# A change to a kernel

A Trainium2 kernel in raw Bass. Each change is traced through the code before it is run; then its result is given, and at the end why.

## The inputs

From the reference program:

~~~python
D_MODEL = 1024
BATCH = 1
SEQ = 256
DEPTH = 2
HEAD_DIM = 64
N_HEADS = D_MODEL // HEAD_DIM
D_FF = 4 * D_MODEL
DECAY_LORA = 64
AAA_LORA = 64
GATE_LORA = 160
N_SHIFT_MIX = 6
BLOCK_Q = 128
N_A_LAYERS = DEPTH // 2
N_B_LAYERS = DEPTH - N_A_LAYERS
NORM_EPS = 1e-6
GN_EPS = 64e-5
N_MIXERS = 2
NEG = -1e30
D_FF_2 = 4 * D_MODEL
RET_HEADS = 4
RET_DK = D_MODEL // RET_HEADS
RET_DV = 2 * RET_DK
RET_CHUNK = 128
RET_THETA = 10000.0
RET_IN = 2 * RET_HEADS * RET_DK + 2 * RET_HEADS * RET_DV
MOBA_HEADS = 8
MOBA_DH = D_MODEL // MOBA_HEADS
MOBA_BLOCK = 256
MOBA_TOPK = 3
MOBA_QCHUNK = 8
ROPE_THETA = 500000.0
ROPE_DIM = MOBA_DH // 4
MOBA_IN = 3 * MOBA_HEADS * MOBA_DH
_drawn_inputs = setup_inputs
def setup_inputs(seed=0):
    out = dict(first_inputs(seed))
    for name, value in second_inputs(seed + 1).items():
        if name != "x":
            out[name + "_2"] = value
    return out
def setup_inputs(seed=0):
    import zlib
    import numpy as np
    out = dict(_drawn_inputs(seed))
    spreads = {}
    factors = {'rwkv_w1': 8.0,
     'rwkv_w2': 8.0,
     'rwkv_a0': 2.977,
     'rwkv_a1': 3.052,
     'rwkv_a2': 3.171,
     'rwkv_k_k': 4.025,
     'rwkv_lnx_w': 2.787,
     'rwkv_lnx_b': 5.155,
     'kv_norm_g': 2.99,
     'k_norm_g': 5.84,
     'attn_norm_g': 5.918,
     'q_norm_g': 6.089,
     'ln_mlp_post_1_2': 2.787,
     'ln_mix_post_1_2': 2.904}
    for name, (base, spread) in spreads.items():
        noise = np.random.default_rng([zlib.crc32(name.encode()), seed]).standard_normal(out[name].shape)
        drawn = base * np.exp(spread * noise) if base else spread * noise
        out[name] = __import__('jax').numpy.asarray(drawn.astype(out[name].dtype))
    for name, factor in factors.items():
        out[name] = (out[name] * factor).astype(out[name].dtype)
    return out
~~~

## The kernel

This version passes the check below. Parts that the changes do not touch are left out, as marked.

~~~python
from contextlib import ExitStack
import numpy as np
import concourse.bass as bass
from concourse import mybir
F32 = mybir.dt.float32
F32R = mybir.dt.float32r
ACT = mybir.ActivationFunctionType
ALU = mybir.AluOpType
AXX = mybir.AxisListType.X
P = 128
D = 1024
T = 256
FF = 4096
MT = T // P
KT = D // P
RAW_RING, SPLIT_RING = 4, 2
UK, UN = 4, 512
NH = 16
HD = 64
# ... lines 20 to 123 left out
def build(nc, a, out):
    with ExitStack() as ctx:
        def sb(name, shape, dt=F32):
            return ctx.enter_context(nc.sbuf_tensor(name, shape, dt))
        def sem(name):
            return ctx.enter_context(nc.semaphore(name))
# ... lines 130 to 144 left out
        arena = sb("arena", [P, NA])
        psum = [ctx.enter_context(nc.psum_tensor(f"bank{i}", [P, 512], F32)) for i in range(8)]
        def at(off, *dims):
# ... lines 148 to 153 left out
            return v.rearrange(f"p ({' '.join(names)}) -> p {' '.join(names)}", **dict(zip(names, dims)))
# ... lines 155 to 182 left out
        rT, kT, V, G = at(14592, KT, T), at(16640, KT, T), at(18688, MT, D), at(20736, MT, D)
# ... lines 184 to 190 left out
        AR = at(4128, KT * 2, 2, P)
        BE = aT
        Y = at(0, MT, D)
        MB, X2, TI_, TT_ = (at(10496 + 1024 * i, 2, KT, HD) for i in range(4))
        PM = [at(1024, 2, KT, HD), at(8240, 2, KT, HD)]
        MBM = [[at(23296, 2, KT, HD), at(0, 2, KT, HD)], [at(1024, 2, KT, HD), at(9264, 2, KT, HD)]]
        M2 = [at(14592, 4, 3, P), raw[:, 2].rearrange("p k n -> p (k n)")[:, UN:4 * UN].rearrange(
# ... lines 198 to 202 left out
        SA = [at(22784 + 256 * l, 256) for l in range(2)]
        SR = [at(16128 + 256 * l, 256) for l in range(2)]
        S0 = at(23296, KT, P)
# ... lines 206 to 216 left out
        fO, fCAUSAL = at(22192, MT, D), at(7200, 384)
        rDEC, rCOS, rSIN = at(0, RET_H, T), at(1024, T), at(1280, T)
        rQ, rK = at(1536, RET_H, 2, T), at(7168, RET_H, 2, T)
        rV, rG = at(9216, MT, 2 * D), at(13312, MT, 2 * D)
        rA, rB = [at(17408 + 512 * i, 2, T) for i in range(2)], [at(18432 + 512 * i, 2, T) for i in range(2)]
        rPT = [at(o, 384) for o in (19456, 19840, 17408, 17792)]
        RET_BANK = [4, 6, 4, 6]
        POST = at(20224, 2, D)
        PTMP = at(22272, 2, MT, UN)
        mQ, mCOS, mSIN, mSWAP, mCAUSAL = at(0, KT, T), at(2048, T), at(2304, T), at(2560, ROPE), at(2592, 384)
        mTMP, mTMP2 = at(2976, 2, T), at(3488, 2, T)
        mK, mV = at(7168, KT, T), at(9216, MT, D)
        mRB = at(4000, T)
        mL, mE, mPT = at(11264, 2, 384), at(12032, 2, 384), at(12800, 2, 384)
        mO = at(13568, MT, D)
        raw_landed = [sem(f"raw_landed{i}") for i in range(RAW_RING)]
        hi_done, lo_done, unit_used = sem("hi_done"), sem("lo_done"), sem("unit_used")
        acc_read = {"act": sem("acc_read_act"), "dve": sem("acc_read_dve")}
        spread_in, odd_read = sem("spread_in"), sem("odd_read")
        x_in = [sem(f"x_in{i}") for i in range(4)]
        ident_in, const_in, vecs_in, lora_in = sem("ident_in"), sem("const_in"), sem("vecs_in"), sem("lora_in")
        lnrow_in, fox_in, ret_in, moba_in = sem("lnrow_in"), sem("fox_in"), sem("ret_in"), sem("moba_in")
        post_in, out_done = sem("post_in"), sem("out_done")
        ss_done, ms_done, sd_done, rstd_done, xn_ready = (sem(n) for n in (
            "ss_done", "ms_done", "sd_done", "rstd_done", "xn_ready"))
        xn_act = sem("xn_act")
        turned, turned_hi, turned_lo, hT_ready = sem("turned"), sem("turned_hi"), sem("turned_lo"), sem("hT_ready")
        residual, eps_ready = sem("residual"), sem("eps_ready")
        row_ready, half_done = sem("row_ready"), sem("half_done")
        first_columns = sem("first_columns")
        differences, rate_weighted = sem("differences"), sem("rate_weighted")
        pss_done, pms_done, psd_done, ptmp_done = (sem(n) for n in (
            "pss_done", "pms_done", "psd_done", "ptmp_done"))
        up_done, up_low, up_sum, square_done, h_hi, h_lo = (sem(n) for n in (
            "up_done", "up_low", "up_sum", "square_done", "h_hi", "h_lo"))
        dve_step, pool_step = sem("dve_step"), sem("pool_step")
        first_mixed, first_hi, first_lo, mixed, mix_hi, mix_lo, lora1, lora1_act, lora2, lora2_read = (sem(n) for n in (
            "first_mixed", "first_hi", "first_lo", "mixed", "mix_hi", "mix_lo", "lora1", "lora1_act", "lora2", "lora2_read"))
        lw_ready, centred, exps_ready, sq_ready, sums_ready, sums_ms, sums_sd, rn_ready, rn_spread, spread_read = (
            sem(n) for n in ("lw_ready", "centred", "exps_ready", "sq_ready", "sums_ready", "sums_ms", "sums_sd",
                             "rn_ready", "rn_spread", "spread_read"))
        bonus_prod, bonus_sum, bonus_read, prepared, rho_ready, scale_ready = (sem(n) for n in (
            "bonus_prod", "bonus_sum", "bonus_read", "prepared", "rho_ready", "scale_ready"))
        pair_prod, pair_masked, half_prod, half_ready, inv_prod, inv_doubled, step_prod, doubled = (sem(n) for n in (
            "pair_prod", "pair_masked", "half_prod", "half_ready", "inv_prod", "inv_doubled", "step_prod", "doubled"))
        first_masked, level_masked, bonus_copied, bonus_turned = (sem(n) for n in (
            "first_masked", "level_masked", "bonus_copied", "bonus_turned"))
        beta_prod, beta_ready, turn_prod, ti_ready, tt_ready, corner_prod, corner_ready, p1_prod, p1_ready, \
            t12_prod, t12_ready, t22_ready = (sem(n) for n in (
                "beta_prod", "beta_ready", "turn_prod", "ti_ready", "tt_ready", "corner_prod",
                "corner_ready", "p1_prod", "p1_ready", "t12_prod", "t12_ready", "t22_ready"))
        rhs_prod, rhs_ready, sa_prod, sa_ready, y_prod, y_ready, keys_turned, keys_ready, state_prod, \
            state_ready = (sem(n) for n in (
# ... lines 270 to 276 stand in the diff
            "wf_hi", "wf_lo", "f_prod", "f_z", "f_abs", "f_ln", "negc_ready", "zeroed", "bias_in"))
        logits, masked, maxed, expd, e_turned, pt_ready, av_prod, att_out = (sem(n) for n in (
            "logits", "masked", "maxed", "expd", "e_turned", "pt_ready", "av_prod", "att_out"))
        rope_swapped, rope_cos, roped = sem("rope_swapped"), sem("rope_cos"), sem("roped")
        rotated, scores, decayed, ret_prod, ret_ss, ret_ms, ret_sd, ret_out = (sem(n) for n in (
            "rotated", "scores", "decayed", "ret_prod", "ret_ss", "ret_ms", "ret_sd", "ret_out"))
        block = ctx.enter_context(nc.Block())
        def raw_full(u):
            return 16 * (u // RAW_RING + 1)
        @block.sync
        def _(sp):
            def load_unit(name, u, row):
                if u >= RAW_RING:
                    sp.wait_ge(lo_done, 2 * (u - RAW_RING + 1))
                sp.dma_start(raw[:, u % RAW_RING].rearrange("p k n -> p (k n)"), a["w_" + name][row])\
                    .then_inc(raw_landed[u % RAW_RING], 16)
            for q in range(4):
                m, f = q % 2, q // 2
                sp.dma_start(X[:, m, f * UN:(f + 1) * UN], a["x"][:, m, f * UN:(f + 1) * UN]).then_inc(x_in[q], 16)
            sp.dma_start(vecs[:, :, :].rearrange("p v k -> p (v k)"), a["vecs"]).then_inc(vecs_in, 16)
            sp.dma_start(ident[:, :], a["ident"]).then_inc(ident_in, 16)
            load_unit("k", 0, 0)
            load_unit("k", 1, 1)
            for n, dst in (("w1", w1s), ("a1", a1s)):
                sp.dma_start(dst.rearrange("p k n -> p (k n)"), a[n]).then_inc(lora_in, 16)
            load_unit("k", 2, 2)
            load_unit("k", 3, 3)
            sp.dma_start(g1s.rearrange("p k n -> p (k n)"), a["g1"]).then_inc(lora_in, 16)
            for n, dst in (("w2", w2s), ("a2", a2s)):
                for b in range(4):
                    cols, rows = slice(2 * b * P, 2 * (b + 1) * P), slice(b % 2 * LORA, (b % 2 + 1) * LORA)
                    sp.dma_start(dst[rows, cols], a[n][:, cols]).then_inc(lora_in, 16)
            sp.dma_start(g2a[:, :], a["g2a"]).then_inc(lora_in, 16)
            for b in range(4):
                cols = slice(b % 2 * UN, (b % 2 + 1) * UN)
                sp.dma_start(g2b[b * QUARTER:(b + 1) * QUARTER, cols], a["g2b"][:, cols]).then_inc(lora_in, 16)
            for n in CONST_KEEP[1:-1]:
                sp.dma_start(keep[n][:, :], a[n]).then_inc(const_in, 16)
            for name, kt, nn in GEMMS:
                if kt:
                    for i in range(nn * kt // UK):
                        u = U0[name] + i
                        if name == "rwo" and i == 2:
                            sp.wait_ge(y_prod, 8)
                        if name == "rwo" and i == 3:
                            sp.wait_ge(gate_ready, 4)
                        if u >= 4:
                            load_unit(name, u, (0, 2, 1, 3)[i] if name in BY_K else i)
                    continue
                for i in range(MLP_UNITS):
                    load_unit(name, U0[name] + i, i)
            for i in range(4):
                m, h = i // 2, i % 2
# ... lines 330 to 334 left out
        def _(act):
            done = [0]
            def hi_unit(u):
                act.wait_ge(raw_landed[u % RAW_RING], raw_full(u))
                for e in range(2):
                    ks = slice(e * UK // 2, (e + 1) * UK // 2)
# ... lines 341 to 360 left out
            def norm_first():
# ... lines 362 to 368 left out
                for f in range(2):
                    s = slice(f * UN, (f + 1) * UN)
# ... lines 371 to 538 left out
            read_chunk("v", 0, by_token_plain(V))
# ... lines 540 to 566 left out
            read_chunk("v", 1, by_token_plain(V))
# ... lines 568 to 601 left out
            for c in range(2):
                if c:
                    corner(1)
                else:
                    act.wait_ge(kappa_ready, 1)
                for i in range(5):
                    for f in range(2):
                        act.wait_ge(half_prod, 10 * c + 2 * i + f + 1)
                        act.activation(PM[c][:, f], psum[4 + f][:, :].rearrange("p (h s) -> p h s", h=KT), ACT.Copy)\
# ... lines 611 to 621 left out
                for f in range(2):
                    act.wait_ge(doubled, 10 * c + 8 + f + 1)
                    act.activation(PM[c][HD:P, f], TT_[HD:P, f], ACT.Copy).then_inc(t22_ready, 1)
                for f in range(2):
                    act.wait_ge(t12_prod, 2 * c + f + 1)
                    act.activation(PM[c][0:HD, f], psum[6 + f][0:HD, :].rearrange("p (h s) -> p h s", h=KT),
# ... lines 628 to 631 left out
                for g in range(4):
                    G_ = 4 * c + g
                    act.wait_ge(rhs_prod, G_ + 1)
                    act.activation(SR[g % 2], psum[4][:, 0:256], ACT.Copy, scale=-1.0).then_inc(rhs_ready, 1)
# ... lines 636 to 649 left out
                    act.activation(SA[g % 2], psum[4][:, 256:512], ACT.Copy).then_inc(sa_ready, 1)
# ... lines 651 to 787 left out
        def _(dve):
# ... lines 789 to 794 left out
            def lo_unit(u):
                for e in range(2):
                    ks = slice(e * UK // 2, (e + 1) * UK // 2)
# ... lines 798 to 825 left out
            def norm_first():
# ... lines 827 to 830 left out
                for f in range(2):
                    s = slice(f * UN, (f + 1) * UN)
# ... lines 833 to 900 left out
            def post_norm(i, ue, bank0, row):
# ... lines 902 to 917 left out
                for m in range(MT):
# ... lines 919 to 921 left out
                    if m and i < 3:
# ... lines 923 to 925 left out
                        for h, signal in enumerate((first_columns, residual)):
                            s = slice(h * T, (h + 1) * T)
# ... lines 928 to 945 left out
            def head_means(i, scale, eps):
                r, bank = (rn, 2) if i == 0 else (frn, 4)
                dve.wait_ge(sums_ready, i + 1)
                dve.tensor_scalar(r, psum[bank][:, 0:T], scale, eps, ALU.mult, ALU.add).then_inc(sums_ms, 1)
# ... lines 950 to 1002 left out
            def mix_to_lo(j, order, half):
                dve.wait_ge(mix_hi, j)
                s = slice(half * KT, (half + 1) * KT)
                dve.tensor_tensor(XL[:, s], XM[order % 2], XH[:, s].bitcast(F32), ALU.subtract).then_inc(mix_lo, 1)
            def first_to_lo(b):
                dve.wait_ge(first_hi, b + 1)
                s = slice(2 * b, 2 * b + 2)
                dve.tensor_tensor(XL[:, s], XM[0][:, s], XH[:, s].bitcast(F32), ALU.subtract).then_inc(first_lo, 1)
            for b in range(4):
                s = slice(2 * b, 2 * b + 2)
# ... lines 1013 to 1077 left out
            dve.tensor_tensor(AR[:, :, 0], kk16, E1[:, :, 0:P], ALU.mult).then_inc(prepared, 1)
# ... lines 1079 to 1091 left out
            def prepare(c):
# ... lines 1093 to 1099 left out
                for f in range(2):
                    dve.wait_ge(ti_ready, 2 * c + f + 1)
                    dve.transpose(TT_[:, f], TI_[:, f]).then_inc(tt_ready, 1)
            def level(c, i, work):
                for f in range(2):
                    n = 10 * c + 2 * i + f
                    rows = slice(0, P if i < 4 else HD)
                    dve.wait_ge(inv_prod, n + 1)
                    dve.tensor_tensor(TI_[rows, f], TI_[rows, f], bank8(6 + f)[rows], ALU.subtract).then_inc(inv_doubled, 1)
                    if i < 4:
                        dve.wait_ge(inv_doubled, n + 1)
                        dve.transpose(TT_[:, f], TI_[:, f]).then_inc(doubled, 1)
                    else:
                        dve.wait_ge(step_prod, 2 * c + f + 1)
                        dve.tensor_tensor(TT_[:, f], TT_[:, f], bank8(f), ALU.subtract).then_inc(doubled, 1)
                work(i)
            def pair_mask(c, g):
# ... lines 1117 to 1119 left out
                if c == 0 and g < 2:
                    dve.wait_ge(cleared, g + 1)
                for h in range(4):
                    dve.wait_ge(pair_prod, 4 * G_ + h + 1)
                    b = psum[h][:, 0:3 * P].rearrange("p (b t) -> p b t", b=3)
                    for rows, ts in ((slice(0, HD), slice(0, HD)), (slice(0, P), slice(HD, P))):
                        ins = dve.tensor_tensor(M2[g % 2][rows, h, :, ts], b[rows, :, ts], pm[rows, :, ts], ALU.mult)
                    ins.then_inc(pair_masked, 1)
            def state(g):
                dve.wait_ge(state_prod, g + 1)
                for pp in range(2):
                    p = 2 * g + pp
                    dve.scalar_tensor_tensor(S0[:, p], psum[7][:, pp * P:(pp + 1) * P], state_scale[:, p:p + 1],
                                             keep["head_blocks"][:, :], ALU.mult, ALU.mult).then_inc(state_ready, 1)
            def group_norm(r, part):
# ... lines 1135 to 1151 left out
                elif part == 4:
                    dve.wait_ge(gate_ready, r + 1)
                    step(dve.tensor_tensor(y2, y2, G[:, r // 2, (r % 2) * UN:(r % 2 + 1) * UN], ALU.mult))
                else:
                    v = W[:, (r % 2) * UN:(r % 2 + 1) * UN] if r >= 2 else V[:, 0, r * UN:(r + 1) * UN]
                    dve.tensor_tensor(y2, y2, v, ALU.add)\
                        .then_inc(y_done, 1)
            def first_work(i):
                for q in {0: (0,), 4: (1,)}.get(i, ()):
                    dve.wait_ge(acc_read["act"], READ_COUNT[CHUNK0["r"] + q][1])
                    s = slice(q * KT, (q + 1) * KT)
                    dve.tensor_tensor(AR[:, s, 1], r16[:, s], E1[:, s, 1:LW], ALU.mult).then_inc(rho_ready, 1)
                if i == 4:
                    dve.wait_ge(rho_ready, 2)
                    dve.wait_ge(kappa_ready, 1)
                    dve.wait_ge(lo_done, 2 * (U0["rwo"]))
                    for p in range(KT):
                        ins = dve.scalar_tensor_tensor(BONUS[:, p].rearrange("p (c t) -> p c t", c=2),
                                                       AR[:, 2 * p:2 * p + 2, 1], gain("r_k", p),
# ... lines 1171 to 1178 left out
            dve.wait_ge(kappa_ready, 1)
# ... lines 1180 to 1226 left out
            def normed_keys(b):
                dve.wait_ge(rn_spread, 4 + b + 1)
                for f in range(2):
                    s = slice(f * HD, (f + 1) * HD)
                    ins = dve.tensor_tensor(fKP[s, 2 * b + f:NH:8], bank_kt(4 + b)[s], fK[s, b:KT:4], ALU.mult)
                ins.then_inc(spread_read, 1)
            def normed_queries(f, b):
                dve.wait_ge(rn_spread, 8 + b + 1)
                s = slice(f * HD, (f + 1) * HD)
# ... lines 1236 to 1365 left out
            def rope(i, name, src, b):
                s = slice(2 * b, 2 * b + 2)
# ... lines 1368 to 1378 left out
                    read_scaled(name, src, n)
                lo_upto(U0[after] + 3)
                rope(i, name, src, 0)
                rope(i, name, src, 1)
                lo_upto(U0[after] + 4)
                rope(i, name, src, 2)
                rope(i, name, src, 3)
            lo_upto(U0["mo"] + 1)
            attention(NH, MOBA_H, MOBA_D ** -0.5, mL, mCAUSAL, MOBA_D, mO, "mo")
            post_norm(2, U0["mo"] + 4, 0, 0)
            turn_lo("mlp3", (0, 1))
            lo_upto(U0["mlp3"] + 2)
            turn_lo("mlp3", (2, 3))
            mlp(3, None)
            post_norm(3, U0["mlp3"] + MLP_UNITS, 2, 1)
        @block.gpsimd
        def _(pool):
            pool.wait_ge(const_in, 16 * (len(CONST_KEEP) - 2))
            pool.wait_ge(sums_ready, 1)
            pool.dma_start(SPREAD0.rearrange("p k f -> p (k f)"), a["head_spread"]).then_inc(spread_in, 16)
            pool.wait_ge(prepared, 4)
            pool.wait_ge(exps_ready, 2)
            pool.tensor_tensor(k16, k16, E2[:, :, 1:LW], ALU.mult).then_inc(kappa_ready, 1)
            def level_masks(c):
                masks = keep["scan_masks"][:, :].rearrange("p (i s) -> p i s", s=HD)
                pool.wait_ge(ti_ready, 2 * c + 2)
                for i in range(1, 5):
                    for f in range(2):
                        pool.wait_ge(beta_ready, 2 * c + f + 1)
                        if i >= 2:
                            pool.wait_ge(half_prod, 10 * c + 2 * (i - 2) + f + 1)
                        pool.tensor_tensor(MBM[c][i % 2][:, f], MB[:, f], masks[:, 2 + i:3 + i].broadcast_to((P, KT, HD)),
                                           ALU.mult).then_inc(level_masked, 1)
            def gate(r):
                c, cols, n = r // 2, slice((r % 2) * UN, (r % 2 + 1) * UN), 3 * r
                v, gt = V[:, c, cols], G[:, c, cols]
                w = W[:, cols] if c else v
                bs = bonus[:, c * NH + (r % 2) * 8:c * NH + (r % 2) * 8 + 8]
                if c == 0:
                    pool.wait_ge(y_prod, 2 * r + 2)
                    pool.wait_ge(state_prod, 2 * r + 2)
                else:
                    pool.wait_ge(half_prod, 18)
                pool.tensor_tensor(w.rearrange("p (h d) -> p h d", h=8), v.rearrange("p (h d) -> p h d", h=8),
                                   bs.unsqueeze(2).broadcast_to((P, 8, HD)), ALU.mult).then_inc(pool_step, 1)
                pool.wait_ge(pool_step, n + 1)
                pool.tensor_tensor(w, w, LNROW[:, 1, cols], ALU.add).then_inc(pool_step, 1)
                pool.wait_ge(pool_step, n + 2)
                pool.tensor_tensor(w, w, gt, ALU.mult).then_inc(pool_step, 1)
                pool.wait_ge(pool_step, n + 3)
                pool.tensor_tensor(gt, gt, LNROW[:, 0, cols], ALU.mult).then_inc(gate_ready, 1)
            pool.wait_ge(kappa_ready, 1)
            level_masks(0)
# ... lines 1432 to 1440 stand in the diff
            gate(0)
# ... lines 1442 to 1447 stand in the diff
            pool.dma_start(fCAUSAL, a["causal"]).then_inc(fox_in, 16)
            pool.dma_start(SPREAD.rearrange("p k f -> p (k f)"), a["head_spread"]).then_inc(spread_in, 16)
            pool.memset(fKP, 0.0).then_inc(zeroed, 1)
            pool.wait_ge(zeroed, 1)
            pool.wait_ge(negc_ready, 1)
            for f in range(2):
                pool.dma_start(fKP[HD * (1 - f):HD * (1 - f) + 1, f:NH:2, :], negc[8 * f:8 * f + 8, :])\
                    .then_inc(bias_in, 16)
            for f in (1, 0):
                if f:
                    pool.wait_ge(sums_ready, 3)
                else:
                    pool.wait_ge(odd_read, 4)
                pool.dma_start(fQ2[f][HD * (1 - f):HD * (1 - f) + 1].rearrange("p k t -> p (k t)"), a["ones_row"])\
                    .then_inc(bias_in, 16)
            pool.wait_ge(h_lo, 8 * MLP_STEPS)
            for n, dst in (("ret_decay", at(0, RET_H * T)), ("ret_cos", rCOS), ("ret_sin", rSIN)):
                pool.dma_start(dst, a[n]).then_inc(ret_in, 16)
            for i in range(2):
                pool.dma_start(POST[:, i], a[ROWS[2 + i]].partition_broadcast(P)).then_inc(post_in, 16)
            pool.wait_ge(h_lo, 12 * MLP_STEPS)
            for n, dst, k in (("rope_cos", mCOS, ROPE), ("rope_sin", mSIN, ROPE), ("rope_swap", mSWAP, P),
                              ("causal", mCAUSAL, P)):
                pool.dma_start(dst[0:k], a[n]).then_inc(moba_in, 16)
            pool.wait_ge(residual, 24)
            for i in range(2):
                pool.dma_start(POST[:, i], a[ROWS[4 + i]].partition_broadcast(P)).then_inc(post_in, 16)
        @block.tensor
        def _(pe):
            def turn(name, src, banks=None):
                i = TI[name]
                kt = TURNS[i][2]
                for b in banks or range(kt // 2):
                    if name == "reo" and b in (2, 3):
                        pe.wait_ge(turned_lo, SPLIT0[i] + b - 1)
                    if name == "reo" and b in (6, 7):
                        pe.wait_ge(turned_lo, SPLIT0[i] + b - 3)
                    for j in range(2):
                        for m in range(MT):
                            k = 2 * b + j
                            ins = pe.transpose(psum[turn_bank(name, b)][:, j * T + m * P:j * T + (m + 1) * P],
                                               src[:, m, k * P:(k + 1) * P], ident[:, :])
                    ins.then_inc(turned, 1)
            def turn_first():
                for f in range(2):
                    pe.wait_ge(xn_ready, f + 1)
                    pe.wait_ge(xn_act, f + 1)
                    turn("rwkv", XN, (2 * f, 2 * f + 1))
            def feed(name, f):
                pe.wait_ge(residual, RESIDUALS[name] - 2 * (1 - f))
                turn(name, X, (2 * f, 2 * f + 1))
            def feed_by_rows(name):
                for m in range(MT):
# ... lines 1501 to 1514 left out
            def spread_row(col, bank, c0, rows):
                for m in range(MT):
                    ins = pe.matmul(psum[bank][0:rows, c0 + m * P:c0 + (m + 1) * P],
# ... lines 1518 to 1537 left out
            def chunk(name, n, form, half=0, kts=KT, ready=None, by_rows=False, mids=(), parts=None):
# ... lines 1539 to 1542 left out
                for kg in range(kts // UK):
# ... lines 1544 to 1548 left out
                    for k in range(UK):
# ... lines 1550 to 1570 left out
                        if form == "token":
                            for m in range(MT):
                                ins = passes(psum[(g % 2) * 2 + m][:, :], (XH, XL), (whi, wlo),
                                             (slice(None), x, slice(m * P, (m + 1) * P)),
                                             (slice(None), s, k), first, last)
                        else:
                            for f in range(UK):
                                o = psum[(g % 2) * 2 + f // 2][:, (f % 2) * T:(f % 2 + 1) * T]
                                ins = passes(o, (whi, wlo), (XH, XL),
                                             (slice(None), s, k, slice(f * P, (f + 1) * P)),
                                             (slice(None), x), first and f % 2 == 0, last and f % 2 == 1)
                        if k % 2:
                            ins.then_inc(unit_used, 1)
                    if by_rows and kg == kts // UK - 1:
                        pe.wait_ge(lo_done, 2 * u + 2)
                        for m in range(MT):
                            for k in range(UK):
                                x = (half * KT + kg * UK + k) % (2 * KT)
                                ins = passes(psum[(g % 2) * 2 + m][:, :], (XH, XL), (whi, wlo),
                                             (slice(None), x, slice(m * P, (m + 1) * P)),
                                             (slice(None), s, k), False, k == UK - 1)
# ... lines 1592 to 1598 left out
            def mlp(i, after):
                b, name, t0 = U0[f"mlp{i}"], f"mlp{i}", 4 * MLP_STEPS * i
                def up(u, j, kg):
                    for k2 in range(0, UK, 2):
                        kt = kg * UK + k2
                        pe.wait_ge(lo_done, 2 * u + k2 // 2 + 1)
                        if j == 0 and kt == 0 and i >= 2:
# ... lines 1606 to 1608 left out
                            for bank, wh, wl, e in w:
                                if e == 0:
                                    pe.matmul(bank[:, 0:T], wh, XH[:, 0], start=True, stop=False)
                                pe.matmul(bank[:, 0:T], wl, XH[:, e], start=False, stop=False)
                            pe.wait_ge(turned_lo, SPLIT0[TI[name]] + 1)
                            for bank, wh, _, e in w:
                                if e == 0:
                                    pe.matmul(bank[:, T:2 * T], wh, XL[:, 0], start=False, stop=False)
                                else:
                                    ins = pe.matmul(bank[:, :], wh, XHL[:, 1].rearrange("p h t -> p (h t)"),
# ... lines 1619 to 1623 left out
                        for f in range(UK):
                            t = 4 * j + f
                            bank = psum[up_bank(t)]
# ... lines 1627 to 1630 left out
                            cols = slice(f * P, (f + 1) * P)
                            for e in range(2):
                                pe.matmul(bank[:, :], whi[:, u % SPLIT_RING, k2 + e, cols],
                                          XHL[:, kt + e].rearrange("p h t -> p (h t)"), start=(kt + e == 0), stop=False)
                            for e in range(2):
                                ins = pe.matmul(bank[:, 0:T], wlo[:, u % SPLIT_RING, k2 + e, cols], XH[:, kt + e],
# ... lines 1637 to 1641 left out
                def down(u, n, j):
# ... lines 1643 to 1646 left out
                    for q in range(UK * MT):
# ... lines 1648 to 1652 left out
                        ins = passes(psum[2 + 2 * n + m][:, :], (XH, XL), (whi, wlo),
                                     (slice(None), KT + 4 * (j % 2) + k, slice(m * P, (m + 1) * P)),
                                     (slice(None), u % SPLIT_RING, k), j == 0 and k == 0, end and k == UK - 1)
# ... lines 1656 to 1682 left out
            def head_spread(i, r):
                pe.wait_ge(rn_ready, i + 1)
                pe.wait_ge(spread_in, 16 if i == 0 else 32)
                for p in range(KT):
                    q, j = p // 4, p % 4
                    rows = slice(32 * j, 32 * j + 32)
# ... lines 1689 to 1760 left out
            def low_rank(q, w2, t1):
                for half in range(2):
# ... lines 1763 to 1766 left out
                    for j in range(2):
                        for e in range(2):
                            b = 2 * half + e
                            p, rows = 2 * b + j, slice(e * LORA, (e + 1) * LORA)
# ... lines 1771 to 1786 left out
            def gates():
# ... lines 1788 to 1792 left out
                for b in range(4):
                    m, n, rows = b // 2, b % 2, slice(b * QUARTER, (b + 1) * QUARTER)
# ... lines 1795 to 1798 left out
            def half_tiles(c, f, blk):
                rows, ts = slice(f * HD, (f + 1) * HD), slice(c * P + blk * HD, c * P + (blk + 1) * HD)
                return rows, ts, slice(blk * HD, (blk + 1) * HD)
            def prepare(c):
# ... lines 1803 to 1808 left out
                for turned_ in range(2):
# ... lines 1810 to 1812 left out
                    for p in range(KT):
                        for f, blk in ((0, 0), (1, 1), (0, 1), (1, 0)):
                            rows, ts, cols = half_tiles(c, f, blk)
                            o = psum[4 + 2 * turned_ + f][cols, p * HD:(p + 1) * HD]
                            be, kap = BE[rows, p, ts], AR[rows, 2 * p + c, 0, cols]
                            ins = pe.matmul(o, kap if turned_ else be, be if turned_ else kap, start=(p == 0),
                                            stop=(p == KT - 1))
                            if p == KT - 1 and (f, blk) in ((0, 1), (1, 0)):
                                ins.then_inc(turn_prod if turned_ else beta_prod, 1)
                if c == 0:
                    pe.wait_ge(acc_read["act"], READ_COUNT[CHUNK0["r"]][1])
                if c:
                    pe.wait_ge(pair_masked, 16)
                for p in range(KT):
                    for f in range(2):
                        rows, ts, _ = half_tiles(c, f, 0)
                        ins = pe.matmul(psum[f][0:HD, p * HD:(p + 1) * HD], BE[rows, p, ts], AR[rows, 2 * p + c, 0, HD:P],
                                        start=(p == 0), stop=(p == KT - 1))
                        if p == KT - 1:
                            ins.then_inc(corner_prod, 1)
            def r_tiles():
                g = CHUNK0["r"] + 1
                pe.wait_ge(acc_read["act"], READ_COUNT[g - 2][1])
                for kt in range(KT):
                    u, k = U0["r"] + 2 + kt // UK, kt % UK
                    pe.wait_ge(lo_done, 2 * u + k // 2 + 1)
                    for f in range(UK):
                        o = psum[2 + f // 2][:, (f % 2) * T:(f % 2 + 1) * T]
                        ins = passes(o, (whi, wlo), (XH, XL),
                                     (slice(None), u % SPLIT_RING, k, slice(f * P, (f + 1) * P)), (slice(None), kt),
                                     kt == 0 and f % 2 == 0, kt == KT - 1 and f % 2 == 1)
                    if k % 2:
                        ins.then_inc(unit_used, 1)
                    yield kt
            prepare(0)
            r_second = r_tiles()
            for _ in range(3):
                next(r_second)
            def both(bank, w, x, f, blocks=2):
                for p in range(KT):
                    for blk in range(blocks):
                        rows = slice(blk * HD, (blk + 1) * HD)
                        ins = pe.matmul(psum[bank][rows, p * HD:(p + 1) * HD], w[rows, f, p], x[rows, f, p],
                                        start=(p == 0), stop=(p == KT - 1))
                return ins
            def pair_products(c, g):
                G_ = 4 * c + g
                if g:
                    pe.wait_ge(pair_masked, 4 * G_)
                for pp in range(2):
                    p = 2 * g + pp
                    for s, src in enumerate((kT, BE)):
                        for f in range(2):
                            rows = slice(f * HD, (f + 1) * HD)
                            b = psum[2 * pp + f]
                            w = src[rows, p, c * P:(c + 1) * P]
                            if s == 0:
                                pe.matmul(b[:, 0:2 * P], w, AR[rows, 2 * p + c], start=True, stop=False)
# ... lines 1871 to 1881 stand in the diff
                for i in range(5):
                    for f in range(2):
                        n = 10 * c + 2 * i + f
                        if i == 0:
                            pe.wait_ge(ti_ready, 2 * c + f + 1)
                            pe.wait_ge(first_masked, 2 * c + f + 1)
                            pe.wait_ge(corner_ready, 2 * c + f + 1)
                            pe.wait_ge(beta_ready, 2 * c + f + 1)
                        else:
                            pe.wait_ge(inv_doubled, n - 1)
                            pe.wait_ge(level_masked, 8 * c + 2 * (i - 1) + f + 1)
                        both(4 + f, MBM[c][i % 2], TI_, f).then_inc(half_prod, 1)
                    if c == 0 and i < 4:
                        next(r_second)
                    for f in range(2):
                        n = 10 * c + 2 * i + f
                        pe.wait_ge(half_ready, n + 1)
                        if i:
                            pe.wait_ge(doubled, n - 1)
                        else:
                            pe.wait_ge(tt_ready, 2 * c + f + 1)
                        both(6 + f, TT_, PM[c], f, 2 if i < 4 else 1).then_inc(inv_prod, 1)
                        if i == 4:
                            both(f, PM[c], TT_, f).then_inc(step_prod, 1)
                    if c == 0 and i == 0:
                        next(r_second)
                for f in range(2):
                    pe.wait_ge(inv_doubled, 10 * c + 8 + f + 1)
                    for p in range(KT):
                        ins = pe.matmul(psum[4 + f][HD:P, p * HD:(p + 1) * HD], X2[0:HD, f, p], TI_[0:HD, f, p],
                                        start=(p == 0), stop=(p == KT - 1))
                    ins.then_inc(p1_prod, 1)
                for f in range(2):
                    pe.wait_ge(doubled, 10 * c + 8 + f + 1)
                    pe.wait_ge(p1_ready, 2 * c + f + 1)
                    for p in range(KT):
                        ins = pe.matmul(psum[6 + f][0:HD, p * HD:(p + 1) * HD], X2[HD:P, f, p], TT_[HD:P, f, p],
                                        start=(p == 0), stop=(p == KT - 1))
                    ins.then_inc(t12_prod, 1)
                if c == 0:
                    pe.wait_ge(kappa_ready, 1)
                    pe.wait_ge(rho_ready, 1)
                    pe.wait_ge(acc_read["act"], READ_COUNT[CHUNK0["r"] + 1][1])
                pair_products(c, 0)
                pe.wait_ge(t12_ready, 2 * c + 2)
                pe.wait_ge(t22_ready, 2 * c + 2)
                if c == 0:
                    pe.wait_ge(bonus_prod, 1)
                    for p in range(KT):
                        q, j = p // 4, p % 4
                        ins = pe.matmul(psum[7][32 * j:32 * j + 32, 0:T], keep["head_window"][:, 14 - 2 * q:46 - 2 * q],
                                        BONUS[:, p], start=(q == 0), stop=(q == 1))
                    ins.then_inc(bonus_sum, 1)
                    pe.wait_ge(rho_ready, 2)
                for g in range(4):
                    G_ = 4 * c + g
                    if G_:
                        pe.wait_ge(sa_ready, G_)
                    if c:
                        pe.wait_ge(state_ready, 2 * g + 2)
                        carried(c, g, 4, 0)
# ... lines 1943 to 1950 stand in the diff
                        for q in range(2):
                            ins = pe.transpose(psum[7][:, T + q * P:T + (q + 1) * P], rn[:, q * P:(q + 1) * P], ident[:, :])
                        ins.then_inc(bonus_turned, 1)
                    if g < 3:
                        pair_products(c, g + 1)
                    if c == 0:
                        if g:
                            pe.wait_ge(keys_ready, g)
                        for s, src in enumerate((BE, kT)):
                            for pp in range(2):
                                k = (2 * s + pp) * P
# ... lines 1962 to 1975 stand in the diff
                    if c:
# ... lines 1977 to 1988 stand in the diff
                        if g == 0:
                            pe.wait_ge(bonus_read, 2)
                        else:
                            pe.wait_ge(state_ready, 2 * g)
                        for pp in range(2):
                            o = psum[7][:, pp * P:(pp + 1) * P]
                            pe.matmul(o, KB[:, pp], SA[g % 2][:, pp * P:(pp + 1) * P], start=(pp == 0), stop=False)
                            ins = pe.matmul(o, KB[:, 2 + pp], V[:, 0, (2 * g + pp) * P:(2 * g + pp + 1) * P],
                                            start=False, stop=(pp == 1))
                        ins.then_inc(state_prod, 1)
            pe.wait_ge(y_done, 3)
            turn("rwo", Y, (0, 1))
            def both_columns(name, ready, ahead, after=None):
                for kg in range(2):
                    for n in range(2):
                        g, u = CHUNK0[name] + n, U0[name] + 2 * kg + n
                        if kg == 0:
                            pe.wait_ge(acc_read["act"], READ_COUNT[g - 2][1])
                        by_rows = after is None and kg == 1 and n == 1
                        if kg == 0 and n == 0:
                            for b in range(2):
                                pe.wait_ge(lo_done, 2 * u + b + 1)
                                pe.wait_ge(turned_hi, SPLIT0[TI[name]] + b + 1)
                                for k in (2 * b, 2 * b + 1):
                                    for m in range(MT):
                                        o, x = psum[(g % 2) * 2 + m][:, :], XH[:, k, m * P:(m + 1) * P]
                                        pe.matmul(o, x, whi[:, u % SPLIT_RING, k], start=(k == 0), stop=False)
                                        pe.matmul(o, x, wlo[:, u % SPLIT_RING, k], start=False, stop=False)
                                pe.wait_ge(turned_lo, SPLIT0[TI[name]] + b + 1)
                                for k in (2 * b, 2 * b + 1):
                                    for m in range(MT):
                                        ins = pe.matmul(psum[(g % 2) * 2 + m][:, :], XL[:, k, m * P:(m + 1) * P],
                                                        whi[:, u % SPLIT_RING, k], start=False, stop=False)
                                ins.then_inc(unit_used, 1)
                            continue
                        for q in range(UK * MT):
                            k, m = (q % UK, q // UK) if by_rows else (q // MT, q % MT)
                            kt = kg * UK + k
                            if m == 0 and k % 2 == 0:
                                pe.wait_ge(lo_done, 2 * u + k // 2 + 1)
                            if n == 0 and m == 0 and k % 2 == 0:
                                ready(kt // 2)
                            if n == 1 and kt == 1 and m == 0:
                                ahead()
                            if n == 1 and kt == 7 and m == 0 and after:
                                feed(after, 0)
                            ins = passes(psum[(g % 2) * 2 + m][:, :], (XH, XL), (whi, wlo),
                                         (slice(None), kt, slice(m * P, (m + 1) * P)), (slice(None), u % SPLIT_RING, k),
                                         kt == 0, kt == KT - 1)
                            if by_rows and q == UK - 1:
                                ins.then_inc(half_done, 1)
                            if not by_rows and m and k % 2:
# ... lines 2041 to 2053 left out
            def query_sums_and_forget():
# ... lines 2055 to 2058 left out
                for k in range(KT):
                    cols = slice(k * NH, (k + 1) * NH)
# ... lines 2061 to 2229 left out
~~~

## The check

Each version is built for the chip and then run in the instruction-level simulator with its race detector on. The run must end, and the outputs must be finite and agree with the reference within bounds. A version can fail by a data race, a semaphore race, a deadlock, NaN or inf, wrong values, a read of memory that it has not written, or a refusal by the build. The simulator fills memory that was never written with NaN and refuses most reads of bytes that still belong to an earlier tile.

## Change 1, to the kernel above

~~~diff
--- before.py
+++ after.py
@@ -270,7 +270,7 @@
                 "rhs_prod", "rhs_ready", "sa_prod", "sa_ready", "y_prod", "y_ready",
                 "keys_turned", "keys_ready", "state_prod", "state_ready"))
         rest_ready, rate_ready = sem("rest_ready"), sem("rate_ready")
-        kappa_ready, cleared = sem("kappa_ready"), sem("cleared")
+        kappa_ready, cleared, tail_zeroed = sem("kappa_ready"), sem("cleared"), sem("tail_zeroed")
         y_centred, y_squared, gn_ms, gn_sd, y_done, gate_ready = (sem(n) for n in (
             "y_centred", "y_squared", "gn_ms", "gn_sd", "y_done", "gate_ready"))
         wf_hi, wf_lo, f_prod, f_z, f_abs, f_ln, negc_ready, zeroed, bias_in = (sem(n) for n in (
@@ -1432,9 +1432,13 @@
             pool.wait_ge(level_masked, 8)
             pool.wait_ge(rho_ready, 2)
             pool.memset(M2[0][HD:P, :, :, 0:HD].rearrange("p h b t -> p (h b) t"), 0.0).then_inc(cleared, 1)
+            def zero_tail(c):
+                pool.wait_ge(t22_ready, 2 * c + 2)
+                pool.memset(TT_[HD:P].rearrange("p f h s -> p (f h s)"), 0.0).then_inc(tail_zeroed, 1)
             pool.wait_ge(lo_done, 2 * (U0["rwo"]))
             for i in range(2):
                 pool.dma_start(LNROW[:, i], a[ROWS[i]].partition_broadcast(P)).then_inc(lnrow_in, 16)
+            zero_tail(0)
             pool.wait_ge(bonus_sum, 1)
             pool.memset(M2[1][HD:P, :, :, 0:HD].rearrange("p h b t -> p (h b) t"), 0.0).then_inc(cleared, 1)
             pool.wait_ge(lnrow_in, 32)
@@ -1442,6 +1446,7 @@
             level_masks(1)
             for r in range(1, 4):
                 gate(r)
+            zero_tail(1)
             pool.wait_ge(h_lo, 4 * MLP_STEPS)
             pool.dma_start(wf.rearrange("p k n -> p (k n)"), a["wf"]).then_inc(fox_in, 16)
             pool.dma_start(fbias[0:NH, :], a["f_bias"]).then_inc(fox_in, 16)
@@ -1871,11 +1876,13 @@
                             else:
                                 pe.matmul(b[:, 2 * P:3 * P], w, AR[rows, 2 * p + c, 1], start=False, stop=True)\
                                     .then_inc(pair_prod, 1)
+            TOKEN_HALVES = (slice(0, HD), slice(HD, P))
             def carried(c, g, bank, which):
                 for pp in range(2):
                     p = 2 * g + pp
-                    pe.matmul(psum[bank][:, pp * P:(pp + 1) * P], AR[:, 2 * p + c, which], S0[:, p],
-                              start=(pp == 0), stop=False)
+                    for t in TOKEN_HALVES:
+                        pe.matmul(psum[bank][t, pp * P:(pp + 1) * P], AR[:, 2 * p + c, which, t], S0[:, p],
+                                  start=(pp == 0), stop=False)
             for c in range(2):
                 if c:
                     prepare(1)
@@ -1943,8 +1950,9 @@
                     for h in range(4):
                         hd = (4 * g + h) * HD
                         pe.wait_ge(pair_masked, 4 * G_ + h + 1)
-                        ins = pe.matmul(psum[4][:, h * HD:(h + 1) * HD], M2[g % 2][:, h, 0], V[:, c, hd:hd + HD],
-                                        start=(c == 0 and h == 0), stop=(h == 3))
+                        for t in TOKEN_HALVES:
+                            ins = pe.matmul(psum[4][t, h * HD:(h + 1) * HD], M2[g % 2][:, h, 0, t], V[:, c, hd:hd + HD],
+                                            start=(c == 0 and h == 0), stop=(h == 3))
                     ins.then_inc(rhs_prod, 1)
                     if c == 0 and g == 0:
                         pe.wait_ge(bonus_copied, 1)
@@ -1962,14 +1970,13 @@
                                 ins = pe.transpose(psum[6][:, k:k + P], src[:, 2 * g + pp, 0:P], ident[:, :])
                         ins.then_inc(keys_turned, 1)
                     pe.wait_ge(rhs_ready, G_ + 1)
+                    if g == 0:
+                        pe.wait_ge(tail_zeroed, c + 1)
                     for h in range(4):
                         p, f = 2 * g + h // 2, h % 2
-                        pe.matmul(psum[4][0:HD, 256 + h * HD:256 + (h + 1) * HD], TT_[0:HD, f, p],
-                                  SR[g % 2][0:HD, h * HD:(h + 1) * HD], start=(h == 0), stop=(h == 3))
-                    for h in range(4):
-                        p, f = 2 * g + h // 2, h % 2
-                        ins = pe.matmul(psum[4][HD:P, 256 + h * HD:256 + (h + 1) * HD], PM[c][:, f, p],
-                                        SR[g % 2][:, h * HD:(h + 1) * HD], start=(h == 0), stop=(h == 3))
+                        for t, w in zip(TOKEN_HALVES, (TT_, PM[c])):
+                            ins = pe.matmul(psum[4][t, 256 + h * HD:256 + (h + 1) * HD], w[:, f, p],
+                                            SR[g % 2][:, h * HD:(h + 1) * HD], start=(h == 0), stop=(h == 3))
                     ins.then_inc(sa_prod, 1)
                     if G_:
                         pe.wait_ge(y_ready, G_)
@@ -1977,12 +1984,14 @@
                         carried(c, g, 5, 1)
                     for h in range(4):
                         hd = (4 * g + h) * HD
-                        pe.matmul(psum[5][:, h * HD:(h + 1) * HD], M2[g % 2][:, h, 1], V[:, c, hd:hd + HD],
-                                  start=(c == 0 and h == 0), stop=False)
+                        for t in TOKEN_HALVES:
+                            pe.matmul(psum[5][t, h * HD:(h + 1) * HD], M2[g % 2][:, h, 1, t], V[:, c, hd:hd + HD],
+                                      start=(c == 0 and h == 0), stop=False)
                     pe.wait_ge(sa_ready, G_ + 1)
                     for h in range(4):
-                        ins = pe.matmul(psum[5][:, h * HD:(h + 1) * HD], M2[g % 2][:, h, 2],
-                                        SA[g % 2][:, h * HD:(h + 1) * HD], start=False, stop=(h == 3))
+                        for t in TOKEN_HALVES:
+                            ins = pe.matmul(psum[5][t, h * HD:(h + 1) * HD], M2[g % 2][:, h, 2, t],
+                                            SA[g % 2][:, h * HD:(h + 1) * HD], start=False, stop=(h == 3))
                     ins.then_inc(y_prod, 1)
                     if c == 0:
                         pe.wait_ge(keys_ready, g + 1)
~~~

### Trace

1. Hunks in order.
 - Semaphore `tail_zeroed` is added.
 - Pool gains `zero_tail(c)`: it waits `t22_ready >= 2c+2`, then memsets `TT_[HD:P]`. It is called once before the `bonus_sum` wait and once after `gate(3)`.
 - `carried` splits its output partitions into 0:64 and 64:128 (banks 4 and 5).
 - The rhs products (bank 4, columns 0:256) are split the same way.
 - The SA products (bank 4, columns 256:512) now use `TT_[:, f, p]` and SR on all 128 rows. At g == 0 they wait `tail_zeroed >= c+1`.
 - The Y products (bank 5) are split in halves.

2. Operand shapes. `AR[:, 2p+c, which, t]` has K=128 and M=64, and its output `psum[bank][t, ...]` starts at partition 0 or 64. `M2[g%2][:, h, 0, t]` is a 64-column slice of an axis of length 128. Both start partitions are legal column tile positions. The halves are 64 outputs each, and every fp32 output stays inside one bank. Nothing here is refused.

3. Does the split upset accumulation? By the Trainium skill's PSUM page, a start flag clears the bits of the bank only on the quadrants written. For c=0, h=0, the t=0 matmul clears quadrants 0-1 and the t=1 matmul clears quadrants 2-3. At h=1..3 the bits of the new columns are clear, so each half overwrites. For c=1, `carried` has start at pp=0 in both halves, pp=1 overwrites its columns, and the M2 products add with start False. In the SA part, h=0 clears bits while columns 0:256 are already complete, because `rhs_ready` has been waited on. In bank 5 at c=0, h=0 clears each half, and the `M2[..., 2, t]` products add. The arithmetic is preserved.

4. Does SA with K=128 give the same value? The old product used rows 0:64 of TT_ and SR. The new one adds rows 64:128 of TT_ times rows 64:128 of SR. `act.activation(SR[g % 2], psum[4][:, 0:256], ...)` writes all 128 rows of SR, so they are written and finite. With TT_'s lower rows zero the extra term is zero. PE orders itself behind the memset through `pe.wait_ge(tail_zeroed, c + 1)` at g=0, and g=1..3 follow on the same queue. The value is right if the memset falls at a proper time.

5. Is the memset legal? `TT_` is `at(10496 + 3072, 2, KT, HD)`, offsets 13568 to 14592. `TT_[HD:P]` flattens to 64 partitions by 1024 fp32 elements in SBUF, which Pool may write.

6. Could it deadlock at c=0? Pool needs `level_masked` 8, `rho_ready` 2, `lo_done` and `t22_ready` 2. All of these belong to work that PE does not put behind the SA products of g=0. PE issues `bonus_sum` before the g loop, so Pool's second `cleared` follows. `pair_products(0, 1)` needs `pair_masked` 4 only. At c=1, `gate(1)` needs `y_prod` 4 and `state_prod` 4, both from c=0. `gate(2)` and `gate(3)` need `half_prod` 18, reached at c=1, i=3. PE reaches its wait for `tail_zeroed` 2 after those. No cycle shows.

7. Who still reads `TT_[HD:P]` when Pool clears it? There are three readers near the end of the levels.
 - `both(f, PM[c], TT_, f)` increments `step_prod`. DVE waits `step_prod` before it writes TT_ and increments `doubled`, and ACT waits `doubled` before `t22_ready`. This reader is ordered.
 - ACT's copy `act.activation(PM[c][HD:P, f], TT_[HD:P, f], ACT.Copy).then_inc(t22_ready, 1)` is ordered by its own increment.
 - PE's T12 product is `pe.matmul(psum[6 + f][0:HD, ...], X2[HD:P, f, p], TT_[HD:P, f, p], ...)`, whose completion is `t12_prod`. It starts after `doubled` and `p1_ready`.

8. Does `t22_ready >= 2c+2` imply that the T12 product is complete? ACT runs both t22 copies behind `doubled` alone, and only in the next loop does it wait `t12_prod, 2 * c + f + 1`. So at `t22_ready` = 2 (c=0) or 4 (c=1), the PE matmuls of f=0 and f=1 may be waiting or streaming. Any `p1_ready` work in the unprinted ACT lines would precede the start of T12, not its end.

9. Does some other Pool wait cover it? At c=0 Pool passed `rho_ready` 2, which DVE gives after an ACT read of the second r chunk. The place of that read on ACT is not printed, so an accidental ordering for c=0 cannot be excluded. `lo_done` at `2 * U0["rwo"]` concerns weights whose last products PE issues by level i=3.

10. At c=1 no such doubt remains. Before `zero_tail(1)` Pool has passed `level_masks(1)` (`half_prod` up to 16), `gate(1)` (`y_prod` 4, `state_prod` 4) and `gate(2)`/`gate(3)` (`half_prod` 18). It then waits `t22_ready` 4. The c=1 T12 product comes after `half_prod` 20, `doubled` 20 and `p1_ready` 3 and 4. Its completions are `t12_prod` 3 and 4, and ACT waits for those only after issuing t22 copies 3 and 4. No printed increment that Pool has observed comes from after the T12 matmuls. PE's wait on `tail_zeroed` orders the later SA reads and does nothing for the earlier T12 reads. Pool's write of `TT_[HD:P]` and PE's read of the same bytes are unordered.

11. Could the race be harmless because zeros arrive late? Engines run independently and only semaphores order them. If the memset wins, T12 takes zeros and SA is wrong. If PE wins, the values are right, but the pair remains unordered for a race detector.

12. Next rewrite of TT_: DVE's transposes for c=1 follow `ti_ready`, whose producer's waits are unprinted. PE reads TT_ in SA after the c=0 memset, so any wait that covers those SA reads covers the memset too.

13. Weighing: accumulation flags, shapes, values and waits without a cycle all hold. The memset of `TT_[HD:P]` against the T12 product's moving operand is unordered, possibly at c=0 and by the printed lines at c=1. The forecast is a data race between Pool and PE on TT_.

Verdict before the run: it fails with a data race (chance of passing: 7 in 100).

### Result

The version failed with a data race.

~~~text
RaceCondition: Single-core race (core 0)
WRITE(arena) without proper synchronization with prior op READ(arena) which is PE instruction #1001, but this WRITE is only synchronized with PE instructions through #1000.
Prior Instruction I-7088 :  PE Matmult wait:S[p1_ready]>=1 out=[dt.float32@bank6_set:[[512, 64], [1, 64]]] in=[dt.float32@arena_set+1570048:[[24320, 64], [1, 64]], dt.float32@arena_set+1568000:[[24320, 64], [1, 64]]] start_tensor_calc=True stop_tensor_calc=False tile_size=(64, 64) tile_position=(64, 0) 
Current Instruction I-5875 :  PL Memset wait:S[t22_ready]>=2 out=[dt.float32@arena_set+1570048:[[24320, 64], [1, 1024]]] mode=Const constant=0  update:S[tail_zeroed]++1
~~~

## Trying a fix

Step 8 found this fault: the PE Matmult waiting `p1_ready` >= 1 (I-7088) reads arena_set+1570048, which the Pool Memset (I-5875) overwrites after `t22_ready` >= 2 alone, at c=0. A repair must make Pool wait for T12's completion, `t12_prod`, for both f and both c.

~~~diff
--- before.py
+++ after.py
@@ -1435,4 +1435,5 @@
             def zero_tail(c):
                 pool.wait_ge(t22_ready, 2 * c + 2)
+                pool.wait_ge(t12_prod, 2 * c + 2)
                 pool.memset(TT_[HD:P].rearrange("p f h s -> p (f h s)"), 0.0).then_inc(tail_zeroed, 1)
             pool.wait_ge(lo_done, 2 * (U0["rwo"]))
~~~

`t12_prod` reaches 2c+2 only when both T12 products are complete, and the kept `t22_ready` wait covers ACT's reads. PE issues T12 before it waits for `tail_zeroed`, so no cycle arises; `t12_prod` 3 comes after `tail_zeroed` 1, so the count at c=0 stays exact. The remaining risk is an unprinted later writer of these bytes that is not ordered after the memset, or a fault in the split products. Passing is likely. Chance of passing: 88 in 100.

The patched version failed with a data race.

~~~text
RaceCondition: Serialization hazard (Pool instruction with Q7 core 4 writing SBUF partitions 64-79 then Pool instruction with Q7 core 0 writing SBUF partitions 64-79): the earlier instruction is Pool instruction #44 and engine Pool is only synchronized with Pool instructions through #43 when the current instruction issues; two Q7 cores both reading, or both writing, the same 16 SBUF partitions at the same time can corrupt data and hang the Pool engine (seen on trn2 hardware). Make the Pool engine wait for the earlier instruction's completion before it issues the current one.
Earlier instruction:
I-5936 :  PL TensorTensor wait:S[pool_step]>=12 out=[dt.float32@arena_set+22272:[[24320, 128], [1, 512]]] in=[dt.float32@arena_set+22272:[[24320, 128], [1, 512]], dt.float32@raw_set+6656:[[8192, 128], [1, 512]]] op=AluOpType.mult  update:S[gate_ready]++1
Current instruction:
[cut]
~~~

### A second try, on top of the first

The first fault is gone; another that it hid now shows. Pool #44 (I-5936), waiting `pool_step` >= 12 and raising `gate_ready`, is the last multiply of `gate(3)`: n = 9, and 9 + 3 = 12. It covers all partitions, so core 4 writes 64-79. The current instruction is cut, but core 0 writing 64-79 fits the memset of `zero_tail(1)`, counted from partition 64. Its waits on `t22_ready` and `t12_prod` say nothing of that multiply, and Pool has observed only #43. The added call `zero_tail(1)` set this off. Pool must wait `gate_ready` 4. `zero_tail(0)` needs no such wait: the `level_masked` 8 wait covers the masks, and the memset of `M2[0]` also starts at 64. `gate(0)` starts after `y_prod` 2, which follows `tail_zeroed` 1 and `cleared` 2.

~~~diff
--- before.py
+++ after.py
@@ -1448,4 +1448,5 @@
             for r in range(1, 4):
                 gate(r)
+            pool.wait_ge(gate_ready, 4)
             zero_tail(1)
             pool.wait_ge(h_lo, 4 * MLP_STEPS)
~~~

Each gate raises `gate_ready` once, so 4 counts all four last multiplies, and no core can still be in one when the memset issues. `gate(3)` needs nothing that PE puts behind `tail_zeroed` 2, so the wait adds no cycle. The next printed Pool compute, the memset of `fKP`, comes after `h_lo`, behind the SA products. What remains is a fault in the split products or a left-out writer of the cleared bytes. Chance of passing: 88 in 100.

The patched version passed the check.

The run confirms that the memset is free of both reported races once `t12_prod` 2c+2 and `gate_ready` 4 are awaited, and that the split products pass; the patched version was not run on a chip. The patch cures both faults and keeps all of the change. It gives up only the overlap of the memset with T12 and of the second memset with the last multiply of `gate(3)`.

## Why change 1 failed

The first rule comes from the message and from the Trainium skill's overview: engines run in parallel and only semaphores order them, so a write must be ordered after the completion of each earlier read of its bytes. Before the change no printed Pool instruction named `TT_`.

The second message gives the other rule: two Q7 cores may not both read, or both write, the same 16 partitions at once. In a Pool compute instruction the cores are counted from the operand's start partition, so a memset that starts at partition 64 and a multiply over all partitions give partitions 64-79 to different cores. By the Trainium skill's GPSIMD page, queue order is no barrier between the cores. The current instruction is cut from the second message; that it is the memset of `zero_tail(1)` is inferred, and the pass with `gate_ready` 4 awaited in front of it bears that out. Before the change no printed Pool compute followed `gate(3)` until the one behind `h_lo`.

A chip could be harmed as well: if the memset lands before the T12 read, T12 multiplies zeros and SA goes wrong (not run). The core overlap can corrupt data and hang Pool, as the message says.

The trace in hindsight. The forecast was right about the first fault. Steps 7 and 8 decided it. Step 7 is false in "There are three readers": DVE's in-place `dve.tensor_tensor(TT_[:, f], TT_[:, f], bank8(f), ALU.subtract)` also reads these rows, which makes four; its own `doubled` increment orders it. Step 9 rested on left-out ACT lines and left c = 0 open; the first message settles it. The race of step 10 at c = 1 follows from the printed waits but was not reported; the patched version closes it with `t12_prod` 4. Step 12 rests partly on unprinted `ti_ready` waits. No step set the memset against the Pool instruction before it: step 5 asked only whether Pool may write there, and step 10 listed the waits that Pool had passed without asking whether the last multiply of `gate(3)` was complete. The first run's message hid that second race.

To carry over. When a new write on another engine reuses a live buffer, list every engine's last read of those bytes and check that the write is ordered after each one's completion; a sibling reader's semaphore does not stand in for PE's unless its increment is itself ordered after PE's read. On Pool, also check the earlier Pool instructions that are not yet known to be complete: where one of them gives the same 16 partitions to another core, and both read, or both write, those partitions, the new one must be ordered after its completion.
